# A change to a kernel

A Trainium2 kernel in Tile. Each change is traced through the code before it is run; then its result is given, and at the end why.

## The inputs

From the reference program:

~~~python
D_MODEL = 1024
BATCH = 1
SEQ = 256
DEPTH = 2
N_A_LAYERS = DEPTH // 2
N_B_LAYERS = DEPTH - N_A_LAYERS
HEAD_DIM = 64
SB_HEADS = D_MODEL // HEAD_DIM
NSA_HEADS = D_MODEL // HEAD_DIM
NSA_KV_HEADS = 4
NSA_GROUP = NSA_HEADS // NSA_KV_HEADS
N_BRANCHES = 3
ROPE_DIMS = HEAD_DIM // 4
ROPE_THETA = 500000.0
D_FF = -(-8 * D_MODEL // (3 * 256)) * 256
Q_BLOCK = 128
SEL_Q_BLOCK = 64
CMP_BLOCK = 32
CMP_STRIDE = 16
CMP_HIDDEN = 4 * HEAD_DIM
SEL_BLOCK = 64
N_SEL = 8
N_LOCAL_SEL = 2
WINDOW = 512
EPS = 1e-6
NEG = -1e30
FORCE = 1e4
kernel_name = 'hybrid_stickbreak_nsa_yoco'
_drawn_inputs = setup_inputs
def setup_inputs(seed: int = 0) -> dict:
    key = jax.random.key(seed)
    ks = jax.random.split(key, 22)
    f32 = jnp.float32
    def dense(k, shape):
        return jax.random.normal(k, shape, f32) * shape[-2] ** -0.5
    def gain(k, shape):
        return 1.0 + 0.02 * jax.random.normal(k, shape, f32)
    H, G, Dh = NSA_HEADS, NSA_KV_HEADS, HEAD_DIM
    return {
        'x': jax.random.normal(ks[0], (BATCH, SEQ, D_MODEL), f32),
        'ffn1_norm': gain(ks[1], (DEPTH, D_MODEL)),
        'ffn1_w_in': dense(ks[2], (DEPTH, D_MODEL, 2 * D_FF)),
        'ffn1_w_out': dense(ks[3], (DEPTH, D_FF, D_MODEL)),
        'mix_norm': gain(ks[4], (DEPTH, D_MODEL)),
        'ffn2_norm': gain(ks[5], (DEPTH, D_MODEL)),
        'ffn2_w_in': dense(ks[6], (DEPTH, D_MODEL, 2 * D_FF)),
        'ffn2_w_out': dense(ks[7], (DEPTH, D_FF, D_MODEL)),
        'sb_w_qkv': dense(ks[8], (N_A_LAYERS, D_MODEL, 3 * SB_HEADS * Dh)),
        'sb_w_out': dense(ks[9], (N_A_LAYERS, SB_HEADS * Dh, D_MODEL)),
        'kv_norm': gain(ks[10], (D_MODEL,)),
        'nsa_w_kv': dense(ks[11], (D_MODEL, 2 * N_BRANCHES * G * Dh)),
        'nsa_k_norm': gain(ks[12], (N_BRANCHES, Dh)),
        'cmp_pos_k': 0.1 * jax.random.normal(ks[13], (CMP_BLOCK, Dh), f32),
        'cmp_pos_v': 0.1 * jax.random.normal(ks[14], (CMP_BLOCK, Dh), f32),
        'cmp_k_w1': dense(ks[15], (CMP_BLOCK * Dh, CMP_HIDDEN)),
        'cmp_k_w2': dense(ks[16], (CMP_HIDDEN, Dh)),
        'cmp_v_w1': dense(ks[17], (CMP_BLOCK * Dh, CMP_HIDDEN)),
        'cmp_v_w2': dense(ks[18], (CMP_HIDDEN, Dh)),
        'nsa_w_in': dense(ks[19], (N_B_LAYERS, D_MODEL, H * Dh + N_BRANCHES * H)),
        'nsa_q_norm': gain(ks[20], (N_B_LAYERS, Dh)),
        'nsa_w_out': dense(ks[21], (N_B_LAYERS, H * Dh, D_MODEL)),
    }
def setup_inputs(seed=0):
    import zlib
    import numpy as np
    out = dict(_drawn_inputs(seed))
    spreads = {}
    factors = {'ffn1_norm': 4.698,
     'mix_norm': 4.026,
     'ffn2_norm': 5.656,
     'kv_norm': 8.0,
     'nsa_k_norm': 8.0,
     'cmp_pos_k': 8.0,
     'cmp_pos_v': 23.049,
     'nsa_q_norm': 8.0}
    for name, (base, spread) in spreads.items():
        noise = np.random.default_rng([zlib.crc32(name.encode()), seed]).standard_normal(out[name].shape)
        drawn = base * np.exp(spread * noise) if base else spread * noise
        out[name] = __import__('jax').numpy.asarray(drawn.astype(out[name].dtype))
    for name, factor in factors.items():
        out[name] = (out[name] * factor).astype(out[name].dtype)
    return out
~~~

## The kernel

This version passes the check below. Parts that the changes do not touch are left out, as marked.

~~~python
from contextlib import ExitStack
import numpy as np
import concourse.bass as bass
import concourse.tile as tile
from concourse import mybir
F32 = mybir.dt.float32
R = mybir.dt.float32r
BF = mybir.dt.bfloat16
AF = mybir.ActivationFunctionType
OP = mybir.AluOpType
AX = mybir.AxisListType
PSUM = bass.MemoryType.PSUM
P = 128
S = 256
# ... lines 15 to 22 stand in the diff
G = 4
DH = 64
NC_ = 15
EPS = 1e-6
NEG = -1e30
# ... lines 28 to 37 left out
V_G = 0
# ... lines 39 to 42 left out
V_N = V_PV + 40
Q_BLOCKS = [[0, 1], [2, 3, 4], [5, 6, 7]]
Q_COLS = [304, 384, 384]
def _head(p, hh):
    return (2 * (p // 4) + hh) * 4 + p % 4
# ... lines 48 to 66 stand in the diff
                pair, form, q = x
# ... lines 68 to 73 stand in the diff
                self.order[u] = len(self.order)
                self.loads.append(u)
                self.need.append(len(self.loads))
        self.rank = sorted(self.order, key=self.order.get)
    def raw_tile(self, u):
        if u not in self.raw:
            self.raw[u] = self.pool.tile([P, 1024], F32, tag="wraw", bufs=self.raws, name=f"wraw{u}")
        return self.raw[u]
    def load_part(self, j, parts, u):
        src = self.units[u]
        n = src.shape[-1]
        sl = slice(j * n // parts, (j + 1) * n // parts)
        self.nc.sync.dma_start(self.raw_tile(u)[:, sl], src[:, sl])
    def load(self):
        if self.nl >= len(self.loads):
            return False
# ... lines 90 to 99 stand in the diff
            if i >= self.raws and self.rank[i - self.raws] >= self.ns:
                return False
            self.load_part(0, 1, x)
        self.nl += 1
        return True
    def ahead(self, n):
        u = min(self.ns + n, len(self.units) - 1)
        while self.nl < self.need[u]:
            if not self.load():
                return
    def split_part(self, u, j, parts):
        if u not in self.hi:
            self.hi[u] = self.pool.tile([P, 1024], R, tag="wh", bufs=self.bufs, name=f"wh{u}")
            self.lo[u] = self.pool.tile([P, 1024], R, tag="wl", bufs=self.bufs, name=f"wl{u}")
        sl = slice(j * 1024 // parts, (j + 1) * 1024 // parts)
        raw = self.raw.pop(u) if j == parts - 1 else self.raw[u]
        self.nc.scalar.activation(self.hi[u][:, sl], raw[:, sl], AF.Copy)
        self.nc.vector.tensor_tensor(self.lo[u][:, sl], raw[:, sl], self.hi[u][:, sl].bitcast(F32), op=OP.subtract)
        self.ns += j == parts - 1
    def form(self, pair, form, q):
        nc, raw = self.nc, pair.raw
        if form == "12s" and q == 0:
            nc.vector.tensor_tensor(raw[0], raw[0], raw[1], op=OP.add)
        if form == "22s" and q == 0:
            nc.vector.tensor_tensor(raw[0], raw[0], raw[3], op=OP.add)
            nc.gpsimd.dma_start(raw[1], raw[3], accum_op=OP.add)
        return raw[Pair.BASE[form]][:, q * 1024:(q + 1) * 1024]
    def pump(self, slack=1, low=LOW):
        u = self.ns
        if u >= (self.limit if slack else len(self.units)) or u >= self.nd + self.bufs - slack:
            return False
        self.ahead(0)
        if self.nl < self.need[u]:
            return False
        nc = self.nc
        x = self.units[u]
        hi = self.hi[u] = self.pool.tile([P, 1024], R, tag="wh", bufs=self.bufs, name=f"wh{u}")
        lo = self.lo[u] = self.pool.tile([P, 1024], R, tag="wl", bufs=self.bufs, name=f"wl{u}")
        prio = self.tc.cur_priority
        self.tc.cur_priority = prio + low
        if isinstance(x, tuple):
            n, raw = 1024, self.form(*x)
# ... lines 142 to 149 stand in the diff
        self.ns += 1
        self.ahead(AHEAD)
        return True
    def done(self, n=1):
        self.nd += n
    def take(self):
        u = self.nt
        while self.ns < u + 1:
            assert self.pump(0)
# ... lines 159 to 168 stand in the diff
PAIRS = {k: len({x[0] for x in v if x[0] in "ABCD"}) for k, v in PLANS.items()}
PRODUCT = {"1": "11", "5": "12s", "2": "21", "6": "22s", "3": "22", "7": "12t", "4": "21s"}
def build(tc, ctx, a, out):
    nc = tc.nc
    pr = ctx.enter_context(tc.tile_pool(name="pr", bufs=1, side="right"))
    pr.tile([P, 40], F32, name="padr")
    cp = ctx.enter_context(tc.tile_pool(name="cp", bufs=1))
    wp = ctx.enter_context(tc.tile_pool(name="wp", bufs=1, side="right"))
    rp = ctx.enter_context(tc.tile_pool(name="rp", bufs=1))
# ... lines 178 to 182 left out
    def accs(name):
        return [acc(f"{name}{i}") for i in range(2)]
    def zbank(name):
        return ps.tile([P, 512], F32, tag="z", bufs=2, name=name)
# ... lines 187 to 189 left out
        nc.tensor.matmul(o, xh, wh, start=start, stop=False, skip_group_check=True)
        nc.tensor.matmul(o, xh, wl, start=False, stop=False, skip_group_check=True)
        nc.tensor.matmul(o, xl, wh, start=False, stop=stop, skip_group_check=True)
    units = []
    def add(name, n=None):
        w = a[name]
        units.extend(w[i] for i in range(w.shape[0] if n is None else n))
# ... lines 197 to 204 stand in the diff
                units.extend(blk[4 * int(j) + i] for i in n)
            elif x[0] == "c":
                units.extend(out_[2 * int(x[1:]) + i] for i in range(2))
# ... lines 208 to 214 stand in the diff
    add_ffn(1, 0)
    for i in range(2):
        units.extend(a["sbv"][j] for j in range(4 * i, 4 * i + 4))
        units.extend(a["sbqk"][j] for j in range(8 * i, 8 * i + 8))
# ... lines 219 to 238 stand in the diff
    cst = cp.tile([P, C_N], F32, name="cst")
    w2 = cp.tile([P, 2, 2, DH], F32, name="w2")
    nc.scalar.dma_start(vec[:, 0:V_KN], a["vec"][:, 0:V_KN])
    for k in range(4):
        if k < 3:
            nc.sync.dma_start(xT[:, k:k + 1 + k // 2, :], a["xT"][:, k:k + 1 + k // 2, :])
        for u in range(2):
            W.load_part(k % 2, 2, u + 2 * (k // 2))
    W.nl = 4
    nc.sync.dma_start(xT[:, 4:8, :], a["xT"][:, 4:8, :])
    W.load()
    wz = rp.tile([P, P], BF, tag="sqs", bufs=1, name="wz")
# ... lines 251 to 259 left out
    negU = cp.tile([P, P], R, name="negU")
    negO = cp.tile([P, P], R, name="negO")
    msb = cp.tile([P, P], BF, name="msb")
    mns = cp.tile([P, 320], BF, name="mns")[:, 0:288]
    def consts():
        msk = rp.tile([P, 2, S], F32, tag="hg", bufs=4, name="msk").rearrange("p a b -> p (a b)")
# ... lines 266 to 274 left out
    def square(t, hf):
        if hf == 0:
            ssq[t] = rp.tile([P, 16], F32, tag="ssq", bufs=4, name="ssq")
        sc = rp.tile([P, 512], BF, tag="sqs", bufs=1, name="sqs")
        nc.scalar.activation(sc, h[:, t, hf * 512:(hf + 1) * 512], AF.Square, accum_out=ssq[t][:, hf:hf + 1])
    def rstd(t):
        s = rp.tile([P, 16], F32, tag="rss", bufs=4, name="rss")[:, 0:1]
# ... lines 282 to 288 left out
    def split_h(src, t, hf, gi, dst):
        hg = rp.tile([P, 4, P], F32, tag="hg", bufs=4, name="hg")
        dst.parts[t, hf] = hg
        c0 = V_G + gi * 8 + hf * 4
        nc.vector.tensor_tensor(hg, src, vec[:, c0:c0 + 4].unsqueeze(2).to_broadcast([P, 4, P]), op=OP.mult)
        hi = dst[0][:, hf * 4:hf * 4 + 4, t * P:(t + 1) * P]
        lo = dst[1][:, hf * 4:hf * 4 + 4, t * P:(t + 1) * P]
        nc.scalar.activation(hi, hg, AF.Copy)
        nc.vector.tensor_tensor(lo, hg, hi.bitcast(F32), op=OP.subtract)
# ... lines 298 to 307 left out
    class HT:
        def __init__(self, name):
            self.name, self.t, self.parts = name, None, {}
        def __getitem__(self, i):
            if self.t is None:
                self.t = rp.tile([P, 2, 8, S], R, tag="hT", bufs=2, name=f"hT_{self.name}")
            return self.t[:, i]
    def tail(mm, o, fac, targets):
        rs = [None, None]
        for hf in range(2):
# ... lines 318 to 330 left out
        if targets:
            square(1, 0)
            tsplit(0, 1, targets)
# ... lines 334 to 336 left out
        if not targets:
# ... lines 338 to 341 left out
        rs[1] = rstd(1)
        return rs, [lambda: tsplit(1, 0, targets), lambda: tsplit(1, 1, targets)]
    def proj_block(n, hT, first, post, o):
        w = {}
        def piece(i, u2, t):
            if post:
                post.pop(0)()
            for u in (2 * u2, 2 * u2 + 1):
                if u not in w:
                    w[u] = W.take()
                wh, wl = w[u]
                for c in range(2):
                    k = u * 2 + c
                    mm3(o[t], hT[0][:, k, t * P:(t + 1) * P], hT[1][:, k, t * P:(t + 1) * P],
                        wh[:, c * n:(c + 1) * n], wl[:, c * n:(c + 1) * n], k == 0, k == 7)
                if t == 1:
                    W.done()
                W.pump()
        order = [(u, t) for t in range(2) for u in range(2)] if first and post else [(u, t) for u in range(2) for t in range(2)]
        return [lambda i=i, u=u, t=t: piece(i, u, t) for i, (u, t) in enumerate(order)]
    def token_diag(rs):
        d = rp.tile([P, 256], F32, tag="sqs", bufs=1, name="diag")
        for t in range(2):
            nc.vector.tensor_scalar(d[:, t * P:(t + 1) * P], ident, rs[t][:, 2:3], None, op0=OP.mult)
        return d
    def token_row(d, dst):
        p = aux("rB")
        nc.tensor.matmul(p[:, 0:256], negO.bitcast(F32), d, start=True, stop=True)
        nc.scalar.activation(dst[:, 0:256], p[:, 0:256], AF.Copy, scale=0.125)
# ... lines 371 to 395 stand in the diff
            def gtrans(j):
                p = aux("gTp")
                for c in range(2):
                    for t in range(2):
                        nc.tensor.transpose(p[:, c * 256 + t * P:c * 256 + (t + 1) * P],
                                            gs[j, t][:, c * P:(c + 1) * P], ident)
                pv = p.rearrange("p (c t) -> p c t", c=2)
                gp, c0 = part(j)
                hi, lo = gp[0][:, c0:c0 + 2, :], gp[1][:, c0:c0 + 2, :]
                nc.scalar.activation(hi, pv, AF.Copy)
                nc.vector.tensor_tensor(lo, pv, hi.bitcast(F32), op=OP.subtract)
            def twin():
                o = [accs("a"), [zbank(f"b{i}") for i in range(2)]]
                ws = []
                for u in range(4):
                    for j in range(2):
                        wh, wl = W.take()
                        ws.append((wh, wl))
                    for c in range(2):
                        k = 2 * u + c
                        for j in range(2):
                            wh, wl = [x[:, c * 512:(c + 1) * 512] for x in ws[j]]
                            for i, (x, w) in enumerate(((hT[0], wh), (hT[1], wh), (hT[0], wl))):
# ... lines 419 to 422 left out
                    W.done(2)
                    for _ in range(2):
                        W.pump()
                start()
# ... lines 427 to 453 stand in the diff
                    v.tensor_tensor(xf[1][:, i], d[i], xf[0][:, i].bitcast(F32), op=OP.subtract)
                return xf
            B, SN = {}, {}
            def product(x, m):
                i = "ABCD".index(x)
                j0 = NB - 2 * PAIRS[l] + 2 * i
                if m == 1:
                    B["a"], B["c"] = zbank("pa"), zbank("pc")
# ... lines 462 to 464 left out
                k0, t = {1: (0, 0), 2: (4, 0), 4: (4, 1)}.get(m, (0, 0))
                f = {5: 0, 6: 1, 7: 2, 3: 3}.get(m)
                for q in range(2):
                    wh, wl = W.take()
                    for c in range(2):
                        k = 2 * q + c
                        if f is None:
                            xh, xl = [hT[y][:, k0 + k, t * P:(t + 1) * P] for y in range(2)]
                        else:
                            xh, xl = [y[:, f, k, :] for y in forms[0]]
                        mm3(o, xh, xl, wh[:, c * 512:(c + 1) * 512], wl[:, c * 512:(c + 1) * 512],
                            k == 0 and m in (1, 2, 5), k == 3 and m in (2, 3, 4))
# ... lines 477 to 489 stand in the diff
                    nc.vector.tensor_tensor(SN[0], o, SN[0], op=OP.add)
                    nc.scalar.activation(SN[0], SN[0], AF.Silu, scale=rs[0][:, 0:1])
                elif m == 3:
                    nc.vector.tensor_tensor(SN[1], o, SN[1], op=OP.add)
                    gated(0, SN[1], SN[0])
                elif m == 7:
                    nc.vector.tensor_tensor(SN[2], o, SN[2], op=OP.add)
                else:
                    nc.scalar.activation(sn(3), o, AF.Silu, scale=rs[1][:, 0:1])
                    gated(1, SN[2], SN[3])
            live = {}
            def step(x):
                if x[0] == "b":
# ... lines 503 to 509 stand in the diff
                        pc.pop(0)()
                        if len(pc) < 2:
# ... lines 512 to 517 stand in the diff
                    if not oo:
                        oo.extend([accs("o0"), accs("o1")])
                    chunk(2 * int(x[1:]))
                    chunk(2 * int(x[1:]) + 1)
                else:
                    product(x[0], int(x[1]))
            forms, oo, ws = [], [], {}
            def mm(k, t, hf, o=None):
# ... lines 526 to 528 left out
                gp, c0 = part(k // 2)
                c = c0 + k % 2
                mm3(oo[t][hf], gp[0][:, c, t * P:(t + 1) * P], gp[1][:, c, t * P:(t + 1) * P],
                    wh[:, hf * 512:hf * 512 + 512], wl[:, hf * 512:hf * 512 + 512], k == 0, k == 2 * NB - 1)
            def chunk(k):
                for t in range(2):
                    for hf in range(2):
# ... lines 536 to 560 stand in the diff
                ws[k] = W.take()
            if not targets:
                fin = [oo[1][1][:, 0:256], zbank("fin")[:, 0:256]]
                sl = slice(768, 1024)
                nc.vector.scalar_tensor_tensor(h[:, 1, sl], oo[1][1][:, 256:512], half[1], h[:, 1, sl], op0=OP.mult,
                                               op1=OP.add)
            def last(t, hf):
                if not targets and t == 1 and hf == 1:
                    for i, x in enumerate(fin):
                        for k in range(n, n + 4):
                            gp, c0 = part(k // 2)
                            c = c0 + k % 2
# ... lines 573 to 576 left out
                        nc.vector.scalar_tensor_tensor(h[:, 1, sl], x, half[1], h[:, 1, sl], op0=OP.mult, op1=OP.add)
# ... lines 578 to 583 left out
            return tail(last, oo, half, targets)
    def stick(hT, rs, post, targets):
        tc.keep_in_program_order(nc.scalar.preload_act_table_set("natural_log_exp_and_others"))
        with tc.tile_pool(name="sb", bufs=1) as sp:
            oT = [sp.tile([P, 8, S], R, name="oTh"), sp.tile([P, 8, S], R, name="oTl")]
            vp = [[sp.tile([P, 2, 4, 192], R, name=f"vp{i}{x}") for x in "hl"] for i in range(2)]
# ... lines 590 to 594 left out
            def v_evac(i, o):
                for t in range(2):
                    for hh in range(2):
                        hi, lo = [x[:, t, :, hh * 128:hh * 128 + 64] for x in vp[i]]
                        src = o[t].rearrange("p (q b d) -> p q b d", q=4, b=2)[:, :, hh, :]
                        nc.scalar.activation(hi, src, AF.Copy, scale=rs[t][:, 0:1])
                        nc.vector.scalar_tensor_tensor(lo, src, rs[t][:, 0:1], hi.bitcast(F32), op0=OP.mult,
                                                       op1=OP.subtract)
# ... lines 603 to 621 left out
            def evac(p, o):
# ... lines 623 to 625 left out
                for hh in range(2):
                    r, r2 = slice(hh * 64, hh * 64 + 64), slice(64 - hh * 64, 128 - hh * 64)
                    x = sp.tile([P, 768], R, tag=f"qkT{hh}", bufs=2, name="qkT")
                    hi = x[r, 256:768]
# ... lines 630 to 723 left out
            oo = [accs("o0"), accs("o1")]
            ws = []
            def mm(k, t, hf):
                while len(ws) <= k:
                    ws.append(W.take())
                wh, wl = ws[k]
                c = hf * 512
                mm3(oo[t][hf], oT[0][:, k, t * P:(t + 1) * P], oT[1][:, k, t * P:(t + 1) * P],
                    wh[:, c:c + 512], wl[:, c:c + 512], k == 0, k == 7)
            def chunk(k):
                for t in range(2):
                    for hf in range(2):
                        mm(k, t, hf)
                W.done()
                W.pump()
            sums(6)
            chunk(0)
            chunk(1)
            values(6)
            scores(7)
            chunk(2)
            chunk(3)
# ... lines 746 to 758 left out
            return tail(last, oo, [1.0, 1.0], targets)
    def kv_phase(hT, rs, post, st):
        kp = st["pool"]
        kD = st["kD"] = [kp.tile([P, G, 544], R, name=f"kD{x}") for x in "hl"]
# ... lines 763 to 773 stand in the diff
        sm = rp
        for x in range(2):
            nc.gpsimd.memset(V[x][:, :, :, :, 64:128].bitcast(F32), 0.0)
        prev = None
        def evac(b, o):
            for t in range(2):
                r = rs[t][:, 0:1]
                if b == 0:
                    nc.scalar.activation(KC[:, t, :], o[t], AF.Copy, scale=r)
                    continue
                nc.scalar.activation(KR[:, t, b - 1, :], o[t][:, 0:256], AF.Copy, scale=r)
                for ag in range(2):
                    src = o[t][:, 256 + ag * P:256 + (ag + 1) * P].rearrange("p (b d) -> p b d", d=64)
                    vv = V[0][:, ag, b - 1, t, :].rearrange("p (b d) -> p b d", d=64)[:, 0:3:2, :]
                    ll = V[1][:, ag, b - 1, t, :].rearrange("p (b d) -> p b d", d=64)[:, 0:3:2, :]
                    nc.scalar.activation(vv, src, AF.Copy, scale=r)
                    nc.vector.scalar_tensor_tensor(ll, src, r, vv.bitcast(F32), op0=OP.mult, op1=OP.subtract)
        for b in range(3):
            o = accs("kv")
            for i, f in enumerate(proj_block(512, hT, b == 0, post, o)):
                f()
                if b > 0 and i % 2 == 0:
                    tsplit(b - 1, i // 2, st["late"])
# ... lines 797 to 799 left out
        st["evac_last"] = lambda: evac(2, prev)
        X = {}
        def k_norm():
            sq = ksq
            kf = ta[:, 1024:2048]
            nc.gpsimd.tensor_tensor(sq, kf, kf, op=OP.mult)
            s = sm.tile([P, 16], F32, tag="kss", bufs=1, name="kss")[:, 0:16]
            nc.vector.tensor_reduce(s, sq.rearrange("p (n d) -> p n d", d=DH), axis=AX.X, op=OP.add)
            nc.vector.tensor_scalar(s, s, 1.0 / DH, EPS, op0=OP.mult, op1=OP.add)
            r = sm.tile([P, 16], F32, tag="ksr", bufs=1, name="ksr")[:, 0:16]
            nc.gpsimd.tensor_tensor(r, s, mhalf, op=OP.pow)
            X["r"] = r
        def k_scale():
            kv = KR.rearrange("p t b (g d) -> p (t b g) d", d=DH)
            nc.gpsimd.tensor_tensor(kv, kv, X["r"].unsqueeze(2).to_broadcast([P, 16, DH]), op=OP.mult)
            for t in range(2):
                for b in range(2):
                    g = vec[:, V_KN + DH * (b + 1):V_KN + DH * (b + 2)]
                    v = KR[:, t, b, :].rearrange("p (g d) -> p g d", d=DH)
                    nc.gpsimd.tensor_tensor(v, v, g.unsqueeze(1).to_broadcast([P, G, DH]), op=OP.mult)
# ... lines 820 to 823 left out
        def k_trans(ag):
# ... lines 825 to 829 left out
            for hh in range(2):
                src = p[hh * 64:hh * 64 + 64, :].rearrange("p (t c) -> p t c", t=2)
                kv = [[x[d * 64:d * 64 + 64, 2 * ag + hh, :].rearrange("p (t c) -> p t c", t=2)[:, :, 0:256]
                       for d in range(2)] for x in kD]
                for d in range(2):
                    nc.scalar.activation(kv[0][d], src, AF.Copy)
                for d in range(2):
                    nc.vector.tensor_tensor(kv[1][d], src, kv[0][hh].bitcast(F32), op=OP.subtract)
        def c_trans(i, gp):
            p = aux("xtp")
            src = KC[:, :, i * 256 + gp * P:i * 256 + (gp + 1) * P].rearrange("p t (g d) -> p t g d", d=DH)
            for r in range(2):
                nc.vector.tensor_copy(dup[:, :, :, r, :], src)
            for g in range(2):
                for t in range(2):
                    nc.tensor.transpose(p[:, g * 256 + t * P:g * 256 + (t + 1) * P],
                                        dup[:, t, g, :, :].rearrange("p r d -> p (r d)"), ident)
            pv = p.rearrange("p (g s) -> p g s", g=2)
            nc.scalar.activation(xt[0:64, 2 * gp:2 * gp + 2, :], pv[0:64], AF.Copy)
# ... lines 849 to 855 stand in the diff
                for g in range(G):
                    src = xt[:, g, ch * 16:ch * 16 + 240].rearrange("p (i c two) -> p c i two", c=8, two=2)[:, :, :, 0]
                    pos = vec[:, v0 + ch * 8:v0 + ch * 8 + 8].unsqueeze(2).to_broadcast([P, 8, 15])
                    nc.gpsimd.tensor_tensor(xb[:, ch * 8:ch * 8 + 8, g, 0:15], src, pos, op=OP.add)
            xv = tb[:, 1024:2048].rearrange("p (c m) -> p c m", c=16)
            hi, lo = [X["xb"][i].rearrange("p a (b c) -> p (a b) c", c=P)[:, :, y * 64:y * 64 + 64] for y in range(2)]
            nc.scalar.activation(hi, xv, AF.Copy)
            nc.vector.tensor_tensor(lo, xv, hi.bitcast(F32), op=OP.subtract)
        def c_hidden(q):
            if q == 0:
                X["o"] = aux("hid")
            o = X["o"]
            xb_ = [X["xb"][i].rearrange("p a b -> p (a b)") for i in range(2)]
            for u in range(2 * q, 2 * q + 2):
# ... lines 870 to 876 left out
                        nc.tensor.matmul(oi, x, wh[:, w0:w0 + 256], start=k == 0 and i == 0, stop=False,
                                         skip_group_check=True)
                        nc.tensor.matmul(oi, x, wl[:, w0:w0 + 256], start=False, stop=k == 15, skip_group_check=True)
                W.done()
# ... lines 881 to 887 stand in the diff
        def c_out():
            p = aux("hidT")
            for k in range(2):
# ... lines 891 to 897 stand in the diff
            o = aux("co")
            for i in range(2):
                for k in range(2):
                    nc.tensor.matmul(o[0:64, i * 64:i * 64 + 64], hT_[:, k, i * 64:i * 64 + 64], w2[:, i, k, :],
                                     start=(k == 0), stop=(k == 1))
            co = fp.tile([64, 2, 64], F32, tag="co", bufs=1, name="co")
            nc.vector.tensor_copy(co.rearrange("p a b -> p (a b)"), o[0:64, 0:128])
            X["co"] = [co[:, 0, :], co[:, 1, :]]
        def c_key():
            co = X["co"][0]
# ... lines 908 to 910 left out
            nc.vector.tensor_reduce(s[:, 0:1], sq, axis=AX.X, op=OP.add)
            nc.vector.tensor_scalar(s[:, 0:1], s[:, 0:1], 1.0 / DH, EPS, op0=OP.mult, op1=OP.add)
            nc.gpsimd.tensor_tensor(s[:, 1:2], s[:, 0:1], mhalf[0:64, 0:1], op=OP.pow)
            kd = X["kd"] = fp.tile([64, 2, 64], F32, tag="kd", bufs=1, name="kd")
            nc.vector.scalar_tensor_tensor(kd[:, 0, :], co, s[:, 1:2], vec[0:64, V_KN:V_KN + DH], op0=OP.mult,
# ... lines 916 to 918 left out
        def c_key_t():
            p = aux("kcT")
            nc.tensor.transpose(p[:, 0:64], X["kd"].rearrange("p a b -> p (a b)"), ident[0:64, 0:64])
            pv = p[:, 0:64].rearrange("p (g i) -> p g i", g=G)
            hi, lo = [x[:, :, 256:272] for x in kD]
            nc.scalar.activation(hi, pv, AF.Copy)
            nc.vector.tensor_tensor(lo, pv, hi.bitcast(F32), op=OP.subtract)
        def c_val_t():
            p = aux("vcT")
            for ag in range(2):
                nc.tensor.matmul(p[0:64, ag * 64:ag * 64 + 64], cst[0:64, C_SEL + ag * 64:C_SEL + ag * 64 + 64],
                                 X["co"][1], start=True, stop=True)
            pv = p[0:64, 0:128].rearrange("p (a d) -> p a d", a=2)
            for i in range(2):
                for hh in range(2):
                    m = cst[0:64, C_HH + 2 * i + hh:C_HH + 2 * i + hh + 1]
                    hi, lo = [x[:, :, i, hh * 64:hh * 64 + 64] for x in vcB]
                    nc.scalar.activation(hi, pv, AF.Copy, scale=m)
                    nc.vector.scalar_tensor_tensor(lo, pv, m, hi.bitcast(F32), op0=OP.mult, op1=OP.subtract)
# ... lines 938 to 945 stand in the diff
        t1 = rp.tile([P, 8, 16], F32, tag="rp1", bufs=1, name="rp1")[0:np_, 0:n, :]
        t2 = rp.tile([P, 8, 16], F32, tag="rp2", bufs=1, name="rp2")[0:np_, 0:n, :]
        cb = c.unsqueeze(1).to_broadcast([np_, n, 16])
        eng.tensor_tensor(t1, v[:, :, 0:16], cb, op=OP.mult)
        for i, j in ((0, 8), (8, 0)):
            sb = s[:, i:i + 8].unsqueeze(1).to_broadcast([np_, n, 8])
            eng.tensor_tensor(t2[:, :, i:i + 8], v[:, :, j:j + 8], sb, op=OP.mult)
        eng.tensor_tensor(v[:, :, 0:16], t1, t2, op=OP.add)
    def nsa(hT, rs, post, targets, st):
        kD, V, vcB = st["kD"], st["V"], st["vcB"]
        tc.keep_in_program_order(nc.scalar.preload_act_table_set("natural_log_exp_and_others"))
        with tc.tile_pool(name="ns", bufs=1) as sp:
            qs = sp.tile([P, H, S], R, name="qs")
            oT = HT("o")
# ... lines 960 to 964 left out
            def q_evac(b, o):
# ... lines 966 to 969 left out
                for t in range(2):
                    ov = o[t][:, 0:n * DH].rearrange("p (n d) -> p n d", d=DH)
                    nc.vector.scalar_tensor_tensor(w[:, t, 0:n, 1, :], ov, rs[t][:, 0:1],
                                                   st["qg"].unsqueeze(1).to_broadcast([P, n, DH]),
                                                   op0=OP.mult, op1=OP.mult)
                    nc.scalar.activation(sq[:, t], ov, AF.Square, scale=rs[t][:, 0:1])
                    if b == 0:
                        nc.scalar.activation(gt[:, t, :], o[t][:, 256:304], AF.Exp, scale=rs[t][:, 2:3])
                hi, qv = w[:, :, 0:n, 0, :], w[:, :, 0:n, 1, :]
# ... lines 979 to 984 left out
                nc.vector.tensor_tensor(qv[:, :, :, 0:16], t1, t2, op=OP.add)
                nc.scalar.activation(hi.bitcast(R), qv, AF.Copy)
                nc.vector.tensor_tensor(qv, qv, hi, op=OP.subtract)
# ... lines 988 to 1015 left out
            def scores(n, banks=accs):
# ... lines 1017 to 1044 left out
                pr = Pm[n] = sp.tile([P, 768], F32, tag="P", bufs=4, name="P")
# ... lines 1046 to 1082 left out
            def ptrans(n):
                pr = Pm.pop(n)
# ... lines 1085 to 1099 left out
            def values(k):
# ... lines 1101 to 1115 left out
                hi, lo = [oT[y][:, 2 * sc:2 * sc + 2, :] for y in range(2)]
# ... lines 1117 to 1137 left out
            oo = None
# ... lines 1139 to 1146 left out
            def chunk(k):
                for t in range(2):
                    for hf in range(2):
                        mm(k, t, hf)
                W.done()
                W.pump()
# ... lines 1153 to 1156 left out
            for n in range(1, 16):
# ... lines 1158 to 1172 left out
                if n >= 12:
                    if n == 12:
                        oo = [accs("o0"), accs("o1")]
                    chunk(n - 12)
# ... lines 1177 to 1187 left out
            return tail(last, oo, [1.0, 1.0], targets)
    tc.keep_in_program_order(nc.scalar.preload_act_table_set("silu_and_others"))
    hT = HT("0")
    def split_x(k, n):
        for i in range(k, k + n):
            nc.scalar.activation(hT[0][:, i, :], xT[:, i, :], AF.Copy, scale=vec[:, i:i + 1])
            nc.vector.scalar_tensor_tensor(hT[1][:, i, :], xT[:, i, :], vec[:, i:i + 1], hT[0][:, i, :].bitcast(F32),
                                           op0=OP.mult, op1=OP.subtract)
# ... lines 1196 to 1204 left out
    W.pump(low=0)
# ... lines 1206 to 1209 left out
    nc.sync.dma_start(vec[:, V_KN:V_N], a["vec"][:, V_KN:V_N])
    nc.sync.dma_start(w2, a["w2"])
    rs = [None, None]
    def start():
        for t in range(2):
            for hf in range(2):
                square(t, hf)
            rs[t] = rstd(t)
        consts()
    def x_parts():
        for i in range(8):
            nc.vector.tensor_scalar(xT[:, i, :], xT[:, i, :], vec[:, i:i + 1], None, op0=OP.mult)
        return {(t, hf): xT[:, 4 * hf:4 * hf + 4, t * P:(t + 1) * P] for t in range(2) for hf in range(2)}
    n1 = HT("m0")
    rs, post = ffn("f10", hT, rs, [], [(1, n1)], start=start, parts=x_parts)
    n2 = HT("f20")
    rs, post = stick(n1, rs, post, [(2, n2)])
    n3 = HT("kv")
    n4 = HT("f11")
    rs, post = ffn("f20", n2, rs, post, [(3, n3)])
    with tc.tile_pool(name="kvp", bufs=1, side="right") as kp:
        st = {"pool": kp, "late": [(4, n4)]}
        fes = ExitStack()
        fp1 = st["fp"] = fes.enter_context(ffn_pool("f11"))
        qg = st["qg"] = kp.tile([P, DH], F32, name="qg")
# ... lines 1235 to 1241 stand in the diff
    ffn("f21", n6, rs, post, [])
def _consts():
    c = np.zeros((P, C_N), np.float32)
    i = np.arange(P)
    c[:, C_ID:C_ID + P] = np.eye(P)
# ... lines 1247 to 1262 left out
    co, si = tables(np.tile(end, G))
# ... lines 1264 to 1272 left out
def _layout(x):
# ... lines 1274 to 1278 left out
    o["xT"] = cc(xx.T.reshape(8, P, S).transpose(1, 0, 2))
    def w_in(w, n):
        v = w.reshape(4, 2, P, 2, NB, 256).transpose(4, 0, 2, 1, 3, 5)[:n]
# ... lines 1282 to 1309 left out
    c0 = np.concatenate([col(0), col(1), np.array(gates)])
    c1 = np.concatenate([col(p) for p in range(2, 8)])
# ... lines 1312 to 1314 left out
    vec = np.zeros((P, V_N), np.float32)
# ... lines 1316 to 1339 left out
~~~

## The check

Each version is built for the chip and then run in the instruction-level simulator with its race detector on. The run must end, and the outputs must be finite and agree with the reference within bounds. A version can fail by a data race, a semaphore race, a deadlock, NaN or inf, wrong values, a read of memory that it has not written, or a refusal by the build. The simulator fills memory that was never written with NaN and refuses most reads of bytes that still belong to an earlier tile. Tile gives a tile its slot at its first write; tiles of one tag take their slots in the order in which the code first writes them, while other ready work may be reordered; a deadlock over slots is found when the kernel is built.

## Change 1, to the kernel above

~~~diff
--- before.py
+++ after.py
@@ -15,8 +15,8 @@
 D = 1024
 FF = 2816
 NB = FF // 256
-J1 = 6
-CMP_J = 6
+S_HID = 11
+S_KEPT = 10
 LOW = 100
 AHEAD = 9
 H = 16
@@ -48,19 +48,20 @@
 class Pair:
     FORMS = ["11", "12s", "21", "22s", "22", "12t", "21s"]
     BASE = {"11": 0, "12s": 0, "22s": 0, "21s": 0, "12t": 1, "21": 2, "22": 3}
+    USES = [["21s"], ["12t"], ["21", "22s"], ["22s", "22"]]
     NEEDS = {"11": 0, "12s": 1, "21": 2, "22s": 3, "22": 3, "12t": 3, "21s": 3}
-    def __init__(self, name, src):
-        self.name, self.src, self.raw = name, src, {}
+    def __init__(self, name, src, turn):
+        self.name, self.src, self.raw, self.at = name, src, {}, {}
+        self.slot = [3, 2, 1, 0] if turn else [0, 1, 2, 3]
 class Weights:
     def __init__(self, tc, pool, units, raws, bufs):
         self.tc, self.nc, self.pool, self.units = tc, tc.nc, pool, units
         self.raws, self.bufs = raws, bufs
         self.raw, self.hi, self.lo = {}, {}, {}
-        self.on_pool = ()
         self.kept = None
         self.limit = len(units)
         self.nl = self.ns = self.nt = self.nd = 0
-        self.loads, self.need, self.order = [], [], {}
+        self.loads, self.need, self.order, self.until = [], [], {}, {}
         seen = {}
         for u, x in enumerate(units):
             if isinstance(x, tuple):
@@ -68,6 +69,7 @@
                 if pair not in seen:
                     seen[pair] = len(self.loads)
                     self.loads += [(pair, b, y) for b in range(4) for y in range(2)]
+                pair.at[form] = u
                 y = 1 if form in ("12s", "22s") else q
                 self.need.append(seen[pair] + 2 * Pair.NEEDS[form] + y + 1)
             else:
@@ -90,10 +92,12 @@
         x = self.loads[self.nl]
         if isinstance(x, tuple):
             pair, b, q = x
-            if self.kept is None:
+            s = pair.slot[b]
+            if self.kept is None or q == 0 and self.until.get(s, -1) >= self.ns:
                 return False
             if q == 0:
-                pair.raw[b] = self.kept.tile([P, 2048], F32, tag=f"wk{b}", bufs=2 if b < 2 else 1, name=f"wk{b}{pair.name}")
+                self.until[s] = max(pair.at[x] for x in Pair.USES[b])
+                pair.raw[b] = self.kept.tile([P, 2048], F32, tag=f"wk{pair.slot[b]}", bufs=1, name=f"wk{b}{pair.name}")
             self.nc.sync.dma_start(pair.raw[b][:, q * 1024:(q + 1) * 1024], pair.src[2 * b + q])
         else:
             i = self.order[x]
@@ -142,8 +146,7 @@
         else:
             n, raw = x.shape[-1], self.raw.pop(u)
         nc.scalar.activation(hi[:, 0:n], raw[:, 0:n], AF.Copy)
-        e = nc.gpsimd if u in self.on_pool else nc.vector
-        e.tensor_tensor(lo[:, 0:n], raw[:, 0:n], hi[:, 0:n].bitcast(F32), op=OP.subtract)
+        nc.vector.tensor_tensor(lo[:, 0:n], raw[:, 0:n], hi[:, 0:n].bitcast(F32), op=OP.subtract)
         if isinstance(x, tuple) and x[1:] == ("22s", 1):
             nc.gpsimd.dma_start(x[0].raw[0], x[0].raw[2], accum_op=OP.add)
         self.tc.cur_priority = prio
@@ -159,10 +162,12 @@
         self.nt += 1
         return self.hi.pop(u), self.lo.pop(u)
 PLANS = {
-    "f10": "b2.0 g0 x b2.1 g1 A1 g2 A5 b3.0 A2 A6 b3.1 A3 b4.0 A7 b4.1 A4 B1 g3 B5 g4 c0 B2 g5 B6 c1 g6 B3 c2 B7 c3 B4 "
+    "f10": "b2.0 g0 x b2.1 g1 A1 A2 b3.0 g2 A5 b3.1 A6 b4.0 A3 A7 b4.1 A4 B1 g3 B5 g4 c0 B2 g5 B6 c1 g6 B3 c2 B7 c3 B4 "
            "c4 C1 C5 c5 g7 C2 C6 g8 c6 C3 C7 c7 C4 c8 g9 g10",
     "f20": "b0 x A1 A2 b1.0 g0 A5 b1.1 A6 b2.0 g1 A3 A7 b2.1 A4 B1 B5 g2 c0 g3 B2 B6 g4 c1 B3 B7 c2 B4 "
            "C1 C5 c3 g5 C2 C6 g6 c4 C3 C7 c5 C4 D1 D5 c6 g7 D2 D6 g8 D3 D7 c7 D4 c8 g9 g10",
+    "f11": "b0.0 s b0.1 s b1.0 s g0 b1.1 s b2.0 s g1 b2.1 s b3.0 s g2 b3.1 s g3 c0 s b4.0 s b4.1 s c1 g4 s b5.0 s b5.1 "
+           "c2 g5 s b6.0 s b6.1 x s A1 g6 A2 s c3 s A5 A6 s A3 c4 s A7 c5 A4 B1 B5 g7 c6 B2 g8 B6 B3 B7 c7 B4 c8 g9 g10",
 }
 PLANS = {k: v.split() for k, v in PLANS.items()}
 PLANS["f21"] = PLANS["f20"]
@@ -197,8 +202,13 @@
     def add_ffn(s, l):
         name = f"f{s}{l}"
         blk, out_, pr = a[f"f{s}i{l}"], a[f"f{s}o{l}"], a[f"f{s}p{l}"]
-        pairs = {}
+        pairs, sides = {}, 0
         for x in PLANS[name]:
+            if x == "s":
+                q, sides = sides - S_HID, sides + 1
+                if 0 <= q < 4:
+                    units.extend(a["cmp"][2 * q + y] for y in range(2))
+                continue
             if x[0] == "b":
                 j, _, u = x[1:].partition(".")
                 n = range(2 * int(u), 2 * int(u) + 2) if u else range(4)
@@ -208,7 +218,7 @@
             elif x[0] not in "gx":
                 if x[0] not in pairs:
                     i = "ABCD".index(x[0])
-                    pairs[x[0]] = Pair(f"{name}{i}", [pr[8 * i + y] for y in range(8)])
+                    pairs[x[0]] = Pair(f"{name}{i}", [pr[8 * i + y] for y in range(8)], i % 2)
                 units.extend((pairs[x[0]], PRODUCT[x[1]], q) for q in range(2))
         units.extend(out_[i] for i in range(2 * NB - 4, 2 * NB))
     units.extend(a["f1i0"][4 * (i % 2) + i // 2] for i in range(8))
@@ -219,20 +229,12 @@
     add("sbo")
     add_ffn(2, 0)
     add("kv")
-    f1i1 = [a["f1i1"][i] for i in range(4 * NB)]
-    units.extend(f1i1[:4 * CMP_J])
-    cw = len(units)
-    for i in range(4):
-        units.extend(a["cmp"][j] for j in range(2 * i, 2 * i + 2))
-        units.extend(f1i1[4 * CMP_J + 2 * i:4 * CMP_J + 2 * i + 2])
-    units.extend(f1i1[4 * CMP_J + 8:])
-    add("f1o1")
+    add_ffn(1, 1)
     add("nsi0"), add("nsi1")
     nso = len(units)
     add("nso")
     add_ffn(2, 1)
     W = Weights(tc, wp, units, raws=5, bufs=6)
-    W.on_pool = {cw, cw + 2}
     h = rp.tile([P, 2, D], F32, name="h")
     xT = rp.tile([P, 2, 8, S], F32, tag="hT", bufs=2, name="xT")[:, 0]
     vec = cp.tile([P, V_N], F32, name="vec")
@@ -371,25 +373,20 @@
         nc.scalar.activation(dst[:, 256:512], p[:, 0:256], AF.Copy)
     def ffn_pool(l):
         return tc.tile_pool(name=f"ffn{l}", bufs=1)
-    def ffn(l, hT, rs, post, targets, side=(), pool=None, start=None, parts=None):
+    def ffn(l, hT, rs, post, targets, side=(), pool=None, start=None, parts=None, room=None):
         side = list(side)
+        nside = len(side)
         with ExitStack() as es:
             fp = pool or es.enter_context(ffn_pool(l))
             gT, gs = {}, {}
-            plan = PLANS.get(l)
+            small = bool(side)
             def part(j):
-                if plan:
-                    if j not in gT:
-                        gT[j] = [fp.tile([P, 2, S], R, tag=f"gT{x}", bufs=6, name=f"gT{x}{l}") for x in "hl"]
-                    return gT[j], 0
-                i = int(j >= J1)
-                if i not in gT:
-                    gT[i] = [fp.tile([P, 2 * (NB - J1 if i else J1), S], R, tag=f"gT{x}{i}", bufs=1,
-                                     name=f"gT{x}{i}{l}") for x in "hl"]
-                return gT[i], 2 * (j - J1 * i)
+                if j not in gT:
+                    gT[j] = [fp.tile([P, 2, S], R, tag=f"gT{x}", bufs=5 if small else 7, name=f"gT{x}{l}") for x in "hl"]
+                return gT[j], 0
             def gate(j, t, o):
-                sil = fp.tile([P, 256], F32, tag="sil", bufs=2, name="sil")
-                g = fp.tile([P, 256], F32, tag="g", bufs=5 if start else 4, name="g")
+                sil = fp.tile([P, 256], F32, tag="sil", bufs=1 if small else 2, name="sil")
+                g = fp.tile([P, 256], F32, tag="g", bufs=3 if small else 5 if start else 4, name="g")
                 nc.scalar.activation(sil, o[t][:, 0:256], AF.Silu, scale=rs[t][:, 0:1])
                 nc.vector.tensor_tensor(g, o[t][:, 256:512], sil, op=OP.mult)
                 gs[j, t] = g
@@ -427,27 +424,14 @@
                 for j in range(2):
                     for t in range(2):
                         gate(j, t, o[j])
-            def block(j, post=(), at=None):
-                o = accs("a")
-                for i, f in enumerate(proj_block(512, hT, True, post, o)):
-                    f()
-                    if i == 2:
-                        gate(j, 0, o)
-                    if i == 1 and side:
-                        side.pop(0)()
-                    if i in at:
-                        at[i]()
-                if side:
-                    side.pop(0)()
-                gate(j, 1, o)
             def xforms(A):
                 v = nc.vector
-                d = [fp.tile([P, 4, P], F32, tag=f"S{i}", bufs=1, name=f"xs{i}") for i in range(4)]
+                d = [A[1, 1], A[0, 0], A[1, 0], A[0, 1]]
                 v.tensor_tensor(d[0], A[1, 1], A[1, 0], op=OP.subtract)
+                v.tensor_tensor(d[2], A[0, 0], A[1, 0], op=OP.subtract)
                 v.scalar_tensor_tensor(d[1], d[0], -1.0, A[0, 0], op0=OP.mult, op1=OP.subtract)
-                v.tensor_tensor(d[2], A[0, 0], A[1, 0], op=OP.subtract)
                 v.scalar_tensor_tensor(d[3], d[1], -1.0, A[0, 1], op0=OP.mult, op1=OP.subtract)
-                t = rp.tile([P, 2, 8, S], R, tag="hT", bufs=2, name=f"xf{l}")
+                t = room() if room else rp.tile([P, 2, 8, S], R, tag="hT", bufs=2, name=f"xf{l}")
                 xf = [t[:, i].rearrange("p a b -> p (a b)").rearrange("p (f k s) -> p f k s", f=4, k=4) for i in range(2)]
                 for i in (0, 1, 3, 2):
                     nc.scalar.activation(xf[0][:, i], d[i], AF.Copy)
@@ -477,13 +461,12 @@
                     W.done()
                     W.pump()
                 def sn(i):
-                    SN[i] = fp.tile([P, 512], F32, tag=f"S{i}", bufs=1, name=f"S{i}")
+                    SN[i] = fp.tile([P, 512], F32, tag=f"S{i % 3}", bufs=1 if small else 2, name=f"S{i}")
                     return SN[i]
                 def gated(t, y, z):
-                    g = fp.tile([P, 512], F32, tag=f"G{t}", bufs=1, name="G")
-                    nc.vector.scalar_tensor_tensor(g, y, -1.0, z, op0=OP.mult, op1=OP.mult)
-                    for y in range(2):
-                        gs[j0 + y, t] = g[:, y * 256:(y + 1) * 256]
+                    nc.vector.scalar_tensor_tensor(y, y, -1.0, z, op0=OP.mult, op1=OP.mult)
+                    for i in range(2):
+                        gs[j0 + i, t] = y[:, i * 256:(i + 1) * 256]
                 if m in (1, 5, 6):
                     nc.scalar.activation(sn({1: 0, 5: 2, 6: 1}[m]), o, AF.Copy)
                 elif m == 2:
@@ -503,7 +486,7 @@
                     kind, _, u = x[1:].partition(".")
                     j = int(kind)
                     if j not in live:
-                        o = accs("a")
+                        o = [zbank(f"a{i}") for i in range(2)] if oo else accs("a")
                         live[j] = proj_block(512, hT, True, post, o), o
                     pc, o = live[j]
                     for _ in range(2 if u else 4):
@@ -512,6 +495,10 @@
                             gate(j, 1 - len(pc), o)
                 elif x[0] == "g":
                     gtrans(int(x[1:]))
+                elif x == "s":
+                    side.pop(0)()
+                    if nside - len(side) == S_KEPT + 1:
+                        W.kept = fp
                 elif x[0] == "x":
                     forms.append(xforms(parts() if parts else hT.parts))
                 elif x[0] == "c":
@@ -536,25 +523,12 @@
                         mm(k, t, hf)
                 W.done()
                 W.pump()
-            if plan:
-                W.kept = fp
+            W.kept = None if small else fp
             if start:
                 twin()
-            if plan:
-                for x in plan:
-                    step(x)
-                W.kept = None
-            else:
-                block(0, post, {})
-                for j in range(1, NB):
-                    block(j, (), {1: lambda j=j: gtrans(j - 1)})
-                while side:
-                    side.pop(0)()
-                oo.extend([accs("o0"), accs("o1")])
-                for k in range(2 * NB - 4):
-                    chunk(k)
-                    if k == 0:
-                        gtrans(NB - 1)
+            for x in PLANS[l]:
+                step(x)
+            W.kept = None
             half = [rs[t][:, 1:2] for t in range(2)]
             n = 2 * NB - 4
             for k in range(n, n + 4):
@@ -763,11 +737,11 @@
         V = st["V"] = [kp.tile([P, 2, 2, 2, 192], R, name=f"V{x}") for x in "hl"]
         vcB = st["vcB"] = [kp.tile([64, 2, 2, P], R, name=f"vcB{x}") for x in "hl"]
         fp = st["fp"]
-        ta = fp.tile([P, 2560], F32, tag="gTh1", bufs=1, name="kva")
-        tb = fp.tile([P, 2560], F32, tag="gTl1", bufs=1, name="kvb")
+        ta = fp.tile([P, 2048], F32, tag="wk1", bufs=1, name="kva")
+        tb = fp.tile([P, 2048], F32, tag="wk3", bufs=1, name="kvb")
         KC = ta[:, 0:1024].rearrange("p (t c) -> p t c", t=2)
         KR = ta[:, 1024:2048].rearrange("p (t b c) -> p t b c", t=2, b=2)
-        dup = ta[:, 2048:2560].rearrange("p (t g r d) -> p t g r d", t=2, g=2, r=2)
+        dup = fp.tile([P, 512], F32, tag="S0", bufs=1, name="dup").rearrange("p (t g r d) -> p t g r d", t=2, g=2, r=2)
         xt = tb[:, 0:1024].rearrange("p (g s) -> p g s", g=G)
         xb = tb[:, 1024:2048].rearrange("p (c g i) -> p c g i", c=16, g=G)
         ksq = tb[:, 1024:2048]
@@ -849,7 +823,7 @@
             nc.scalar.activation(xt[64:128, 2 * gp:2 * gp + 2, 0:255], pv[64:128, :, 1:256], AF.Copy)
         def c_blocks(i):
             if i == 0:
-                X["xb"] = HT("xb")
+                X["xb"] = st["xb"] = HT("xb")
                 nc.gpsimd.memset(xb, 0.0)
             v0 = V_PK if i == 0 else V_PV
             for ch in range(2):
@@ -881,7 +855,7 @@
                 W.pump()
             if q < 3:
                 return
-            hid = X["hid"] = fp.tile([64, 512], F32, tag="hid", bufs=1, name="hid")
+            hid = X["hid"] = fp.tile([P, 512], F32, tag="S1", bufs=1, name="hid")[0:64, :]
             nc.scalar.activation(hid, o[64:128, :], AF.Copy)
             nc.vector.tensor_tensor(hid, o[0:64, :], hid, op=OP.add)
             nc.scalar.activation(hid, hid, AF.Silu)
@@ -891,7 +865,7 @@
                 for i in range(2):
                     nc.tensor.transpose(p[:, k * P + i * 64:k * P + i * 64 + 64],
                                         X["hid"][:, i * 256 + k * P:i * 256 + (k + 1) * P], ident[0:64, 0:64])
-            hT_ = X["hidT"] = fp.tile([P, 2, P], F32, tag="hid", bufs=1, name="hidT")
+            hT_ = X["hidT"] = fp.tile([P, 512], F32, tag="S1", bufs=1, name="hidT")[:, 0:256].rearrange("p (a b) -> p a b", a=2)
             nc.vector.tensor_copy(hT_.rearrange("p a b -> p (a b)"), p[:, 0:256])
         def c_out2():
             hT_ = X["hidT"]
@@ -938,8 +912,7 @@
         side = [lambda: (st["evac_last"](), c_trans(0, 0)), lambda: c_trans(0, 1), lambda: c_blocks(0), k_norm,
                 lambda: c_trans(1, 0), lambda: c_trans(1, 1), lambda: c_blocks(1), k_scale,
                 k_rope, lambda: k_trans(0), lambda: k_trans(1)]
-        while len(side) < 2 * CMP_J - 1:
-            side.append(lambda: None)
+        assert len(side) == S_HID
         side += [lambda q=q: c_hidden(q) for q in range(4)] + [lambda: None, c_out, c_out2, lambda: (c_key(), c_val_t()), c_key_t]
         return side
     def rope_on(v, np_, n, c, s, eng=nc.gpsimd):
@@ -1235,7 +1208,7 @@
         nc.vector.tensor_scalar(qg, vec[:, V_QN:V_QN + DH], 0.125, None, op0=OP.mult)
         side = kv_phase(n3, rs, post, st)
         n5 = HT("m1")
-        rs, post = ffn("f11", n4, rs, post, [(5, n5)], side, fp1)
+        rs, post = ffn("f11", n4, rs, post, [(5, n5)], side, fp1, room=lambda: st["xb"].t)
         fes.close()
         n6 = HT("f21")
         rs, post = nsa(n5, rs, post, [(6, n6)], st)
~~~

### Trace

1. The hunks in order.
 - Constants: `J1`, `CMP_J` out; `S_HID = 11`, `S_KEPT = 10` in.
 - `Pair`: `USES`, `at`, `slot` (reversed for odd pairs).
 - `Weights`: `on_pool` out, `until` in. `load` gates a kept slot on `until`; tags `wk0`..`wk3` now have `bufs=1`.
 - `pump`: the low-part subtraction is always on Vector.
 - `PLANS`: `f10` reordered, `f11` added with `s` steps.
 - `add_ffn`: `s` adds `cmp` units; f11's units come from `add_ffn(1, 1)`.
 - `ffn`: `room`, `nside`, `small`; `gT` has 5 or 7 buffers, `sil` 1 or 2, `g` 3, 4 or 5; `block` out.
 - `xforms`: the four differences `d` move from tags `S0`..`S3` into the parts `A`; tile `t` comes from `room()` or from tag `hT`, bufs=2.
 - `sn`: tags `S0`..`S2`, 1 or 2 buffers. `gated`: in place, tag `G` out.
 - `step`: block banks from `zbank` once `oo` exists; `s` step; `W.kept` set late when `small`.
 - kv phase: `ta`, `tb` on `wk1`, `wk3`; `dup` on `S0`; `hid`, `hidT` on `S1`; `st["xb"]`; the f11 call passes `room`.

2. The side list. It holds 11 closures before `c_hidden`, then 4 + 1 + 4 = 9, so 20. In the f11 plan the `s` tokens follow b0.0, b0.1, b1.0, b1.1, b2.0, b2.1, b3.0, b3.1, c0, b4.0, b4.1, g4, b5.0, g5, b6.0, x, A2, c3, A6, c4: 20. The twelfth has `sides` = 11, so q = 0, and side index 11 is `c_hidden(0)`. Units and takes line up for q = 0..3, two `cmp` units each. Closed.

3. `W.kept` in f11 is set when `nside - len(side) == 11`, after `k_trans(1)`. `ta` and `tb` hold `wk1` and `wk3`. `ta`'s last printed readers are the transposes and key work of closures 0 to 10. `tb` is last read by `c_blocks(1)` (index 6) through `xv`. Both are therefore traced before any pair load may claim `wk1` or `wk3`. `dup` is on `S0` and `hid` on `S1`. Does `hid` at s15 collide with `sn(1)` of A6? `hidT` is read by `c_out2` at s18 (index 17, after c3), and A6 comes after that. A1 at `S0` follows `dup`. A5 uses `S2`. Closed for these tags.

4. Kept slots. Pair 0 puts block b in slot b, pair 1 block b in slot 3-b. For pair 0, `until` for slot 3 is the later of units `22s`, `22`. A load with q == 0 is refused while `until[s] >= ns`, so the new tile is only named after the last use was split. For block 0, `USES[0]` is `21s`, the last form, and block 0's raw is read as the base of `22s` and `21s`. `pair.at` holds the q=1 unit, because the loop overwrites it. Block 1 is read by `12t`, block 2 by `21` and the accumulate at `22s`. No read is left over.

5. The arithmetic of `xforms` in place. `d = [A11, A00, A10, A01]`. First A11 becomes A11-A10. Then A10 becomes A00-A10, with A00 still original. Then A00 becomes -(d0)-A00. Last A01 becomes -(d1)-A01. The old order wrote `d[1]` before `d[2]`; the swap keeps A00 alive for `d[2]`. Each operation overwrites only an operand it reads at the same elements, one element in, one out, all two-input fp32 operations, which have no 2-port mode as the Trainium skill's VectorE page states for `tensor_tensor`. Values close.

6. Where do the parts live? For f20 and f21 they are `hT.parts`, tiles of tag `hg`, bufs=4, separate from tag `hT`. For f11, `n4.parts` is filled by `tsplit(b - 1, i // 2, st["late"])`, four calls, four `hg` tiles. For f10 they are not `hg` tiles: the call is `parts=x_parts`, which returns `xT[:, 4 * hf:4 * hf + 4, t * P:(t + 1) * P]`, slices of `xT` itself.

7. Does the slot for `t` in f10 exist? `xT` is `rp.tile([P, 2, 8, S], F32, tag="hT", bufs=2, name="xT")[:, 0]`, the first tile of tag `hT`, first written by the input DMA. `HT("0")` is the second, first written by `split_x`. f10's call gives no `room`, so `t = rp.tile(..., tag="hT", bufs=2, name=f"xf{l}")` is the third tile on two slots. Its first write is `nc.scalar.activation(xf[0][:, i], d[i], AF.Copy)` with i = 0, and `d[0]` is `A[1, 1]` = `xT[:, 4:8, 128:256]`.

8. Can that write start? It needs a slot, so `xT` or `hT_0` must be released. `xT` is released only after its last accessor. Its accessors now include this very activation, the later three activations, and the four `v.tensor_tensor(xf[1][:, i], d[i], ...)` subtractions, every one of which reads `xT` and writes or reads `xf`. The activation waits for the release of `xT`, and that release waits for the activation. Before the change `d` lived in tags `S0`..`S3`: the last access to `xT` was the `d[3]` operation, and the release came before the first write to `xf`.

9. Could `hT_0` be released instead? The f10 plan after `x` still has b2.1, A1, A2, b3.0, and later A4, B1, B2, B4, C1, C2 and C4, all of which read `hT[y][:, k0 + k, ...]`. Could those run early, ahead of A5? A5 needs `forms[0]`, that is `xf`. Its two weight units sit in tags `wh`/`wl` with bufs=6, released only after A5's matmuls. From A5 to C4 there are far more than six further units, and tiles of one tag are first written in code order. A6 and A3 need `forms[0]` too, so the units of A5, A6 and A3 hold all six slots, and C4's weights cannot get slots before A5 finishes. So `hT_0` stays held while A5 waits for `xf`. That way out is closed too, whatever the reordering.

10. The remaining places. For f11, `room` returns `st["xb"].t`, whose last reads are in `c_hidden(3)` at s15, before `x`; it takes no new slot, so the same cycle does not arise there. For f20 the third `hT` tile is claimed while `n2` is live, but `d` sits in `hg`, so no cycle. In `gated`, `y` is `SN[1]` or `SN[2]`, read by `gtrans` later with two buffers per tag in f10; the three tags over four names put `S0` and `S3` together, with two buffers.

11. Space. The f10 pool: `gT` grows by 4 KiB, S tags go from 8 to 12 KiB, `G` drops 4 KiB, `wk` drops from 48 to 32 KiB. It shrinks. In f11 the pool grows by roughly 10 KiB beside the kv pool; the total cannot be formed, since many tiles are left out.

12. Weighing. The self-wait of steps 7 to 9 is certain on every schedule and lies in the first FFN, ahead of any f11 matter. Space in f11 is only a possibility. The forecast is a slot deadlock at build: `xff10` can never be given a slot, since the writes that fill it are the last readers of `xT`.

Verdict before the run: it deadlocks (chance of passing: 4 in 100).

### Result

The version deadlocked.

~~~text
DeadlockException: Deadlock detected!
Tile xff10_445 (needed by I-446, InstActivation from kernel.py::437) is waiting for a slot of tag 'hT' of pool 'rp' (bufs=2); all of that tag's slots are held by hT_0_120, xT_76.
Tile wk2f101_717 (needed by I-718, InstDMACopy from kernel.py::101) is waiting for a slot of tag 'wk1' of pool 'ffnf10' (bufs=1); all of that tag's slots are held by wk1f100_226.
Tile wk3f101_762 (needed by I-763, InstDMACopy from kernel.py::101) is waiting for a slot of tag 'wk0' of pool 'ffnf10' (bufs=1); all of that tag's slots are held by wk0f100_223.
Tile wraw45_808 (needed by I-809, InstDMACopy from kernel.py::88) is waiting for a slot of tag 'wraw' of pool 'wp' (bufs=5); all of that tag's slots are held by wraw30_551, wraw31_579, wraw38_775, wraw39_777, wraw44_779.
Tile wh28_687 (needed by I-689, InstActivation from kernel.py::148) is waiting for a slot of tag 'wh' of pool 'wp' (bufs=6); all of that tag's slots are held by wh18_521, wh19_535, wh22_587, wh23_608, wh26_657, wh27_671.
Tile wk2f102_1084 (needed by I-1085, InstDMACopy from kernel.py::101) is waiting for a slot of tag 'wk2' of pool 'ffnf10' (bufs=1); all of that tag's slots are held by wk1f101_678.
Tile wk3f102_1141 (needed by I-1142, InstDMACopy from kernel.py::101) is waiting for a slot of tag 'wk3' of pool 'ffnf10' (bufs=1); all of that tag's slots are held by wk0f101_675.
If the tiles on a line above must be live at the same time, raise bufs= for their tag or give some of them another tag.
  line 1310, in kernel: program(nc, arrays)
  line 1303, in program: with tile.TileContext(nc) as tc, ExitStack() as ctx:
~~~

## Trying a fix

Steps 7 to 9 found it: `xff10_445`, first written by I-446, waits for tag `hT` (bufs=2), held by `hT_0_120` and `xT_76`; the other lines queue behind. The in-place `d` set it off. `x_parts` must leave `xT`; tag `hg` fits, as in the other FFNs.

~~~diff
--- before.py
+++ after.py
@@ -1191,7 +1191,12 @@
         consts()
     def x_parts():
-        for i in range(8):
-            nc.vector.tensor_scalar(xT[:, i, :], xT[:, i, :], vec[:, i:i + 1], None, op0=OP.mult)
-        return {(t, hf): xT[:, 4 * hf:4 * hf + 4, t * P:(t + 1) * P] for t in range(2) for hf in range(2)}
+        A = {}
+        for t in range(2):
+            for hf in range(2):
+                hg = A[t, hf] = rp.tile([P, 4, P], F32, tag="hg", bufs=4, name="hg")
+                src = xT[:, 4 * hf:4 * hf + 4, t * P:(t + 1) * P]
+                g = vec[:, 4 * hf:4 * hf + 4].unsqueeze(2).to_broadcast([P, 4, P])
+                nc.vector.tensor_tensor(hg, src.bitcast(F32), g, op=OP.mult)
+        return A
     n1 = HT("m0")
     rs, post = ffn("f10", hT, rs, [], [(1, n1)], start=start, parts=x_parts)
~~~

The four multiplications become the last accesses to `xT`, so its slot frees before `xff10` is first written, and the in-place forms stay in F32 tiles. Tag `hg` already has four buffers of this size, so no space is added. `msk` must leave its buffer first, which likely happens inside `consts`. The larger risk is a fault hidden later: the space of the f11 pool beside the kv pool, or one of its single-buffered tags. Chance of passing: 77 in 100.

The patched version passed the check.

The run confirms the cause and the patch, though the patched version was not run on a chip. The patch cures the cycle: no write of `xff10` reads `xT`, and `xforms` still works in place. Given up is scaling `xT` in place; f10 now holds all four `hg` buffers until its forms are split. That `msk` frees its buffer inside `consts` was a guess at left-out lines. The `src.bitcast(F32)` was not tested alone.

## Why change 1 failed

The check states that a tile takes its slot at its first write. That the slot is freed only after the last access is the rule under which both the two holders in the message and the repair make sense. In the passing kernel the last readers of `xT` were the four differences, written to `S0`..`S3`; they precede any write of `xf`, so the slot came free in time.

On a chip. The build stops while the instructions are being ordered, so no program exists and nothing reaches a chip.

The trace in hindsight. Step 8 decided it: the first write of `xff10` reads `xT`, whose release waits for that write. Step 9 closed the other exit, `hT_0`, and the message lists exactly these two holders. Recounted: 20 side steps; for f10, `gT` +4, S tags +4, `G` -4 and `wk` -16 KiB, net -12; for f11, 52 to 62 KiB in the printed tags apart from the unchanged `co` and `kd`, so +10.

The space doubt of step 11 rested on left-out tiles. The patched version keeps f11's layout and passes, which settles it, as it does the f11 `room` alias and the `S` tag sharing of step 10. Step 3 rested partly on left-out key code. Step 9 gives `hT[y][:, k0 + k, ...]` as the read of every entry that it lists, but the blocks `b2.1` and `b3.0` read `hT` in `proj_block`; its conclusion stands. Step 5 carries what the skill's page gives for `tensor_tensor` over to the two `scalar_tensor_tensor` operations, which that statement does not support.

To carry over. When scratch tiles are replaced by in-place work on an input, check whether that input holds a slot of the same tag as the tile the results go to. The first write of the new tile must not read the tile whose release it needs, nor may any other access to that tile have to wait, directly or through other tiles, for that write. At least one holder of the tag must be free of both.
